# A change to a kernel

A Trainium2 kernel in raw Bass. Each change is traced through the code before it is run; then its result is given, and at the end why.

## The inputs

From the reference program:

~~~python
D_MODEL = 1024
BATCH = 1
SEQ = 1024
DEPTH = 1
GLA_HEADS = 4
GLA_KEY_DIM = D_MODEL // 2
GLA_VALUE_DIM = D_MODEL
GLA_HEAD_K = GLA_KEY_DIM // GLA_HEADS
GLA_HEAD_V = GLA_VALUE_DIM // GLA_HEADS
GATE_RANK = 16
GATE_NORMALIZER = 16.0
CHUNK = 64
POOL_GROUPS = 4
POOL_WIDTH = D_MODEL // 2
POOL_GROUP_W = POOL_WIDTH // POOL_GROUPS
POOL_OUT_GROUP_W = D_MODEL // POOL_GROUPS
POOL_WINDOWS = (2, 4, 8, 16)
N_BRANCHES = 2
D_FF = -(-8 * D_MODEL // (3 * 256)) * 256
IN_WIDTH = 2 * GLA_KEY_DIM + 2 * GLA_VALUE_DIM + 2 * GATE_RANK + POOL_WIDTH + N_BRANCHES * D_MODEL
EPS = 1e-6
ML_HEADS = 4
ML_QK = 64
ML_V = 128
ML_CONV = 4
ML_CHUNK = 64
MLA_HEADS = 8
MLA_NOPE = 64
MLA_ROPE = 32
MLA_V = 64
MLA_Q_RANK = 256
MLA_KV_RANK = 128
ROPE_THETA = 10000.0
Q_BLOCK = 128
D_FF_2 = 4 * D_MODEL
ML_WIDTH = ML_HEADS * ML_V
MLA_WIDTH = MLA_HEADS * MLA_V
MIX_WIDTH = ML_WIDTH + MLA_WIDTH
QK_COLS = 2 * ML_HEADS * ML_QK
GATE_COLS = 2 * ML_HEADS
_drawn_inputs = setup_inputs
def setup_inputs(seed=0):
    out = dict(first_inputs(seed))
    for name, value in second_inputs(seed + 1).items():
        if name != "x":
            out[name + "_2"] = value
    return out
def setup_inputs(seed=0):
    import zlib
    import numpy as np
    out = dict(_drawn_inputs(seed))
    spreads = {}
    factors = {'b_decay_fwd': 3.6,
     'b_decay_bwd': 3.493,
     'conv_b_2': 23.009,
     'q_norm_2': 6.955,
     'kv_norm_2': 4.3,
     'ml_head_norm_2': 8.0}
    for name, (base, spread) in spreads.items():
        noise = np.random.default_rng([zlib.crc32(name.encode()), seed]).standard_normal(out[name].shape)
        drawn = base * np.exp(spread * noise) if base else spread * noise
        out[name] = jnp.asarray(drawn.astype(out[name].dtype))
    for name, factor in factors.items():
        out[name] = (out[name] * factor).astype(out[name].dtype)
    return out
~~~

## The kernel

This version passes the check below. Parts that the changes do not touch are left out, as marked.

~~~python
import itertools
from contextlib import ExitStack
import concourse.bass as bass
from concourse import mybir
ALU = mybir.AluOpType
ACT = mybir.ActivationFunctionType
AX = mybir.AxisListType
F32 = mybir.dt.float32
F32R = mybir.dt.float32r
I32 = mybir.dt.int32
BF16 = mybir.dt.bfloat16
P = 128
# ... lines 13 to 15 left out
HALF = 512
EPS = 1e-6
GH = 4
# ... lines 19 to 21 left out
BIG = 3.0e38
VEC_ROWS = [("norm_mix", 8), ("gla_norm", 8), ("pool_scale", 8), ("norm_ffn", 8), ("norm_final", 8),
            ("norm_pre_mix_2", 8), ("norm_post_mix_2", 8), ("norm_pre_mlp_2", 8),
            ("b_decay_fwd", 4), ("b_decay_bwd", 4), ("conv_w_2", 16),
            ("conv_b_2", 4), ("ml_head_norm_2", 4), ("q_norm_2", 2), ("kv_norm_2", 1)]
VEC = {}
NVEC = 0
for _name, _n in VEC_ROWS:
    VEC[_name] = NVEC
    NVEC += _n
# ... lines 32 to 38 stand in the diff
U_IN2 = U_WO + KT
N_IN2 = 17
U_QKV = U_IN2 + N_IN2
U_WO2 = U_QKV + 16
U_END = U_WO2 + 2 + 2 * (KT - 2)
NORMS = [("mix", 0), ("ffn", 8), ("final", 8), ("mix2", 0), ("post_mix", 8),
         ("post_mix_b", 6), ("mlp", 0), ("post_mlp", 8)]
NORM_AT = {}
SQ_BASE = {}
_b = 0
for _i, (_name, _n) in enumerate(NORMS):
    NORM_AT[_name] = _i
# ... lines 51 to 57 stand in the diff
IN_END = (0, 1, 2, 3, 5, 4, 6)
IN_FIRST = (0, 3, 1, 2, 4, 5, 6)
IN_SEQ = [(p, r) for p in range(N_INP) for r in (IN_FIRST if p == 0 else IN_END if p == IN_LAST else IN_ORDER)]
IN_AT = {pr: m for m, pr in enumerate(IN_SEQ)}
N_IN_SEQ = len(IN_SEQ)
IN_OUTS = ("22", "11", "21", "12")
def in_posts(p, r):
    if p == 0 and r in (2, 3):
        return ("u3", "22", "22s") if r == 2 else ()
    return {1: ("u2",), 2: ("u3",), 3: ("22", "22s"), 4: ("11",), 5: ("21", "21s"), 6: ("12", "12s")}.get(r, ())
# ... lines 68 to 115 left out
    for first, versions, at, free in ((0, (1, 2, 3), [order.index(r) for r in range(7)], 7),
                                      (P2, (4, 5, 6, 7), [5, 1, 2, 0, 4, 3, 6], 7)):
# ... lines 118 to 137 left out
def nth(u):
    return u // 2 + 1
class Step:
    def __init__(self, c, s=0, i=0):
        self.c, self.s, self.i = c, s, i
    def __add__(self, k):
        return Step(self.c + k, self.s, self.i)
    def times(self, m, plus=0):
        v = self.c * m + plus
        return self.i * (self.s * m) + v if self.s else v
    @property
    def par(self):
        return self.c % 2
    def nth(self, plus=0):
        v = self.c // 2 + 1 + plus
        return self.i * (self.s // 2) + v if self.s else v
    def landed(self):
        return self.i * (8 * self.s) + LANDED[self.c] if self.s else LANDED[self.c]
SEMS = ("in_sum in_hi in_lo in_product in_first in_post t_fresh t_gained "
# ... lines 157 to 159 left out
        "o_ready o_sum o_stored z_log vtok_ready e_ready sc_fwd kdtok_ready osq_ready r_silu o_rstd o_hi "
        "rmask_ready z_min la_ready b_step dec_ready qk_weighted sc_tile state_step o_norm o_gate "
# ... lines 162 to 170 left out
PAIRED = ("half_ready o_back gab_loaded  r_stored stored unit_out w_landed x_back x1_spilled").split()
LATER = {"sw_sum": ("z_log", 24), "sw_hi": ("e_ready", 32), "sw_lo": ("state_step", 56),
         "s_product": ("kv_ready", 16), "s_first": ("kdtok_ready", 8), "s_post": ("qk_weighted", 32),
         "s_pre": ("b_step", 24), "b_hi": ("vtok_ready", 8), "b_lo": ("la_ready", 8), "t_made": ("dec_ready", 8),
         "t_hi": ("osq_ready", 8), "t_lo": ("z_min", 8), "h_floor": ("o_norm", 2 * GH), "h_square": ("gates_sig", 16),
# ... lines 176 to 182 left out
         "kt_turned": ("yb_scaled", 8), "kw_made": ("o_sum", GH), "u_made": ("lat_sum", 4),
         "latent_hi": ("in_hi", N_IN_SEQ),
         "latent_lo": ("in_lo", N_IN_SEQ),
         "q_copied": ("in_first", N_INP),
         "q_a": ("in_sum", 4 * N_INP),
         "mixm_hi": ("in_product", N_IN_SEQ),
# ... lines 189 to 191 left out
         "pt_high_out": ("z_ready", 2 * GH),
# ... lines 193 to 206 left out
def two_block_kernel(nc, A, out):
# ... lines 208 to 211 left out
    w_in = A["w_in"][0].rearrange("(k p) n -> p k n", p=P)
# ... lines 213 to 239 left out
    with ctx:
        def sb(name, shape, dt=F32, c=ctx):
            return c.enter_context(nc.sbuf_tensor(name, shape, dt))
        S = {n: ctx.enter_context(nc.semaphore(n)) for n in SEMS}
# ... lines 244 to 264 left out
        whi = sb("w_hi_t", [P, 2, KT * P], F32R)
        wlo = sb("w_lo_t", [P, 2, KT * P], F32R)
# ... lines 267 to 319 left out
        def at(name, shape, kb, dt=F32):
            return nc.alloc_sbuf_tensor_at(name, shape, dt, offset=LEFT + int(kb * KB))
        LEFT = 16512
        R0 = 75.5
        ophi = [at(f"op_hi{r}", [P, 4, HALF], R0 + 16 * r, F32R) for r in range(8)]
        oplo = [at(f"op_lo{r}", [P, 4, HALF], R0 + 16 * r + 8, F32R) for r in range(8)]
        fresh = [at(f"op_raw{r}", [P, 4, HALF], R0 + 16 * r + 8) for r in range(8)]
        ophi3 = [at(f"op3_hi{r}", [P, 3, HALF], R0 + 16 * r, F32R) for r in range(8)]
        oplo3 = [at(f"op3_lo{r}", [P, 3, HALF], R0 + 16 * r + 6, F32R) for r in range(8)]
        fresh3 = [at(f"op3_raw{r}", [P, 3, HALF], R0 + 16 * r + 6) for r in range(8)]
        first_block = at("first_block", [P, 4, HALF], R0 + 112)
        s4_first, p6_first = at("sw_sum4", [P, 4 * P], R0 + 98), at("s_p6", [P, HALF], R0 + 112)
# ... lines 332 to 335 left out
        sums_at = {0: (68, R0 + 122, R0 + 120), 1: (R0 + 112, R0 + 114, R0 + 116),
                   P2: (R0 + 120, R0 + 122, R0 + 124), None: (64, 66, 68)}
        wsums_ = {q: [at(f"sw_sum{q}_{i}", [P, 4 * P], kb) for i, kb in enumerate(kbs)] for q, kbs in sums_at.items()}
        first_, u2a, u2b, u3_ = [at(f"s_{n}", [P, HALF], kb) for n, kb in
                                 (("p0", R0 + 128), ("u2", R0 + 130), ("u2_of_1", R0 + 118), ("u3", 70))]
# ... lines 341 to 345 left out
        sqa, sqb_, ssqA, ssqB = [at(n, [P, T], R0 + kb) for n, kb in
                                 (("sq_a", 32), ("sq_b", 36), ("sq_sum_a", 40), ("sq_sum_b", 28))]
        raw_in2, whi_in2, wlo_in2 = (at("w_raw_in2", [P, KT * P], R0 + 12), at("w_hi_in2", [P, KT * P], R0 + 60, F32R),
                                     at("w_lo_in2", [P, KT * P], R0 + 44, F32R))
        g1hi, g1lo = at("g1hi", [P, KT, T], R0 + 64, F32R), at("g1lo", [P, KT, T], R0 + 96, F32R)
        negg = emcol[:, 0:KT]
        gain_row, sqe = at("gain_rows", [P, T], R0), at("sq_end", [P, T], R0 + 4)
        x3_ring = [at(f"x_by_token{i}", [P, T], R0 + kb) for i, kb in enumerate((8, 12, 64, 68))]
        ylast = at("y_last", [P, 2, T], R0 + 48)
        mask_row = at("mask_row", [P, T], R0 + 128)
# ... lines 356 to 362 left out
        def load_unit(sp, u, src, nk=KT, parts=None):
# ... lines 364 to 378 left out
        def split_head(pool, h, i):
            u, nk, s = head_unit(h, i)
            r, hi, lo = raw[:, u.par, s], whi[:, u.par, s], wlo[:, u.par, s]
# ... lines 382 to 388 left out
            pool.tensor_tensor(hi, r, ones[:, 0:1].to_broadcast([P, nk * P]), ALU.mult).then_inc(S["w_hi"], 1)
            pool.wait_ge(S["w_hi"], u.times(1, 1))
            pool.tensor_tensor(lo, r, hi.bitcast(F32), ALU.subtract).then_inc(S["w_split"], 1)
        def head_weights(h, i):
            u, nk, s = head_unit(h, i)
            return whi[:, u.par, s], wlo[:, u.par, s]
        def split_unit(pool, u, nk=KT, pieces=1):
# ... lines 396 to 404 left out
            for s in cuts:
                ins = pool.tensor_tensor(wlo[:, u.par, s], raw[:, u.par, s], whi[:, u.par, s].bitcast(F32), ALU.subtract)
# ... lines 407 to 411 left out
        def split_lo(pool, u):
            pool.wait_ge(S["w_hi"], u.times(1, 1))
            pool.tensor_tensor(wlo[:, u.par, :], raw[:, u.par, :], whi[:, u.par, :].bitcast(F32), ALU.subtract)\
                .then_inc(S["w_split"], 1)
        def mm_unit(pe, u, xhi, xlo, nk=KT, wait_k=None, pair=None, to=None, ks=None, w=None, begin=True, end=True,
                    halves=(0, 1), back=-1):
            pe.wait_ge(S["w_split"], u.times(1, 1))
            if pair is not None:
                pe.wait_ge(S["unit_out"][(u.c - 1) % 2], nth(u.c - 1))
            elif u.c >= 2:
                pe.wait_ge(S["unit_out"][u.par], u.nth(back))
            out = PS[u.par if pair is None else pair] if to is None else to
            ks = ks or tuple(range(nk))
            hi, lo = w or (whi[:, u.par, :], wlo[:, u.par, :])
# ... lines 426 to 442 left out
        def norm_add(dve, name, k, src=None):
            m = SQ_BASE[name] + k
            sq = stage[:, m % 2, :] if src is None else src
# ... lines 446 to 504 left out
        def stores_before(u, first, before):
            f = first if first % 2 == u.par else first + 1
            return u.nth(-(f // 2 + 1) + before[u.par])
        def store_dve(dve, u, first, before, pair=None):
# ... lines 509 to 512 left out
            dve.tensor_tensor(stage[:, u.par, :], PS[u.par if pair is None else pair][:, :], rstd[:, :],
                              ALU.mult).then_inc(S["unit_out"][u.par], 1)
        def store_act(act, u, dst):
            act.wait_ge(S["unit_out"][u.par], u.nth())
            act.dma_start(dst, stage[:, u.par, :]).then_inc(S["stored"][u.par], 16)
        BEFORE_MIDS = (IN_STORED // 16, IN_STORED // 16)
        B2 = tuple(n + (N_IN - 3) // 2 for n in BEFORE_MIDS)
# ... lines 520 to 617 left out
        LR0 = 3072
        REST0 = LR0 + 32
        def part(t, i, j):
            return t[:, 4 * i:4 * i + 4, j * HALF:(j + 1) * HALF]
        xin = at("xin", [P, C, T], R0 + 16)
        squares = [at(f"x_squares{i}", [P, T], R0 + kb)[:, :] for i, kb in enumerate((0, 4, 8, 12, 56, 60))]
        squares += [ssq[:, :], rstd[:, :]]
        raw_lr = at("w_raw_lr", [P, KT * 32], R0 + 49)
        w_lr = at("w_lr", [P, HALF], R0 + 50, F32R)[:, :].rearrange("p (k c) -> p k c", k=KT)
        vrow = at("vrow", [P, P], R0 + 53)
# ... lines 628 to 668 left out
        def lr_load(sp):
            sp.dma_start(raw_lr.rearrange("p (k c) -> p k c", k=KT), w_in[:, :, LR0:LR0 + 32])\
# ... lines 671 to 696 left out
        thi, tlo = ophi[:4], oplo[:4]
        t1, t2, t3, t4 = fresh[0], fresh[3], fresh[2], fresh[3]
        def piece(k, j):
            return acc[:, k, j * HALF:(j + 1) * HALF]
        in_firsts = [piece(0, 1), piece(4, 1)]
        in_u2 = [piece(0, 0), piece(5, 0)]
        in_u3 = piece(4, 0)
        in_s1, in_s2, in_s3 = piece(2, 1), piece(3, 1), piece(5, 1)
        in_out = [dict(zip(IN_OUTS, (piece(2, 0), piece(3, 0), piece(1, 0), piece(1, 1)))),
                  dict(zip(IN_OUTS, (piece(6, 0), piece(7, 0), piece(7, 1), piece(6, 1))))]
        in_raw = [raw[:, :, :].rearrange("p i (k c) -> p i k c", k=KT),
                  stage[:, :, :].rearrange("p i (k c) -> p i k c", k=KT)]
        w_end = [at("w_hi_end", [P, HALF], 8, F32R), at("w_lo_end", [P, HALF], 12, F32R)]
        def side(p):
            return (p + 1) % 2
        def in_bank(p, r):
            return PS[2 * side(p) + (r in (1, 2, 5))][:, (r in (2, 5, 3, 6)) * HALF:(r in (2, 5, 3, 6)) * HALF + HALF]
        def in_ring(t, m):
            if m == N_IN_SEQ - 1:
                return w_end[t is wlo][:, :]
            return t[:, 1 - m % 4 // 2, m % 2 * HALF:m % 2 * HALF + HALF]
        def in_landed(p):
            return S["w_landed"][side(p)], 16 + 32 * (p // 2 + 1)
        def in_blocks(p):
            t = in_raw[side(p)]
            return [t[:, i, k:k + 4, :].rearrange("p k c -> p (k c)") for i in (0, 1) for k in (0, 4)]
        def in_block(p, r):
            a11, a12, a21, a22 = in_blocks(p)
            return (a11, in_s2, in_s3, in_s1, a12, a22, in_s2)[r]
        def in_single_load(sp, i):
            u = Step(U_IN + 1 + i)
            c = IN_SINGLE[i]
            sp.dma_start(raw[:, i, :].rearrange("p (k c) -> p k c", k=KT), w_in[:, :, c * P:(c + 1) * P])\
# ... lines 730 to 733 left out
            dve.tensor_copy(whi[:, u.par, :], raw[:, 0, :]).then_inc(S["w_hi"], 2)
# ... lines 735 to 738 left out
        def in_single_lo(dve, i):
            u = Step(U_IN + 1 + i)
            dve.wait_ge(S["w_hi"], u.c + 1)
            dve.tensor_tensor(wlo[:, u.par, :], raw[:, i, :], whi[:, u.par, :].bitcast(F32), ALU.subtract)\
               .then_inc(S["w_split"], 2 - i)
        def single_tile(pe, i, k, halves):
            u = Step(U_IN + 1 + i)
            wh, wl = [t[:, u.par, k * P:(k + 1) * P] for t in (whi, wlo)]
# ... lines 747 to 767 left out
        def in_single_out(dve, i):
# ... lines 769 to 776 left out
            ins.then_inc(S["unit_out"][u.par], 1)
        def in_single_store(sp, i):
            u = Step(U_IN + 1 + i)
            sp.wait_ge(S["unit_out"][u.par], u.nth())
            for b in range(2):
                sp.dma_start(proj[IN_SINGLE[i] * P:(IN_SINGLE[i] + 1) * P, b * HALF:(b + 1) * HALF],
                             in_out[0][IN_OUTS[2 * i + b]]).then_inc(S["stored"][0], 16)
        def in_pair_load(sp, p):
            if p < 2:
                sp.wait_ge(S["w_split"], U_IN + 2 + p)
# ... lines 787 to 793 stand in the diff
            i, j = int(what[0]) - 1, int(what[1]) - 1
            c = IN_PAIRS[p][i]
            sp.dma_start(proj[c * P:(c + 1) * P, j * HALF:(j + 1) * HALF], in_out[side(p)][what])\
              .then_inc(S["stored"][side(p)], 16)
        def in_sp(sp):
            in_pair_load(sp, 1)
            in_single_store(sp, 0)
            in_single_store(sp, 1)
            for p in range(N_INP):
                if p == 4:
# ... lines 804 to 807 left out
                outs = ("21", "11", "12") if p == IN_LAST else ("11", "21", "12")
                in_store(sp, p, outs[0])
                if p == IN_LAST - 1:
                    sp.wait_ge(S["in_lo"], IN_AT[p, 6] + 1)
                    sp.wait_ge(*in_landed(IN_LAST))
                    for u in (MID0, MID0 + 1):
# ... lines 814 to 816 left out
                if p == IN_LAST - 1:
# ... lines 818 to 820 left out
        def in_sum(pool, p, which):
            a11, a12, a21, a22 = in_blocks(p)
            if which == 1:
                pool.wait_ge(*in_landed(p))
                if p:
                    pool.wait_ge(S["in_lo"], IN_AT[p - 1, 3] + 1)
# ... lines 827 to 829 left out
            elif which == 2:
                pool.wait_ge(S["in_sum"], IN_SUM[p, 1])
                if p:
                    pool.wait_ge(S["in_lo"], IN_AT[p - 1, 6] + 1)
                pool.tensor_tensor(in_s2, in_s1, a11, ALU.subtract).then_inc(S["in_sum"], 1)
            elif which == 3:
                if p == 0:
                    pool.wait_ge(S["t_fresh"], 2)
                else:
                    pool.wait_ge(S["in_lo"], IN_AT[p - 1, 2] + 1)
                pool.tensor_tensor(in_s3, a21, a11, ALU.subtract).then_inc(S["in_sum"], 1)
            else:
                pool.wait_ge(S["in_sum"], IN_SUM[p, 2])
                pool.wait_ge(S["in_lo"], IN_AT[p, 1] + 1)
                pool.tensor_tensor(in_s2, a12, in_s2, ALU.subtract).then_inc(S["in_sum"], 1)
        def in_hi(act, m):
            p, r = IN_SEQ[m]
            act.wait_ge(*in_landed(p))
            if r in IN_SUM_OF:
                act.wait_ge(S["in_sum"], IN_SUM[p, IN_SUM_OF[r]])
            if m >= 4:
                act.wait_ge(S["in_product"], m - 3)
            else:
                act.wait_ge(S["unit_done"], U_IN + 2 + m // 2)
            if m == N_IN_SEQ - 1:
                act.wait_ge(S["stored"][0], IN_STORED)
            act.activation(in_ring(whi, m), in_block(p, r), ACT.Copy).then_inc(S["in_hi"], 1)
        def in_lo(eng, m):
            eng.wait_ge(S["in_hi"], m + 1)
            eng.tensor_tensor(in_ring(wlo, m), in_block(*IN_SEQ[m]), in_ring(whi, m).bitcast(F32), ALU.subtract)\
               .then_inc(S["in_lo"], 1)
        def in_pool(pool):
            lr_split(pool)
            pool.wait_ge(S["x_spilled"], 16)
            pool.wait_ge(S["t_fresh"], 1)
# ... lines 865 to 869 left out
        def in_product(pe, m):
# ... lines 871 to 881 left out
            if (p, r) == (0, 1):
                pe.wait_ge(S["unit_out"][0], 1)
            if (p, r) == (1, 0):
                pe.wait_ge(S["unit_out"][0], 2)
# ... lines 886 to 894 left out
            for k in range(4):
                wh, wl = in_ring(whi, m)[:, k * P:(k + 1) * P], in_ring(wlo, m)[:, k * P:(k + 1) * P]
# ... lines 897 to 899 left out
            mm.then_inc(S["in_product"], 1)
        def in_pe(pe):
# ... lines 902 to 907 left out
            for m in range(N_IN_SEQ):
                if m == IN_AT[IN_LAST, 3]:
                    pe.wait_ge(*count("lr_part", 7))
                    pe.wait_ge(S["in_post"], IN_POST[IN_LAST - 1, "12"])
                    decay(pe, 0, 0)
                in_product(pe, m)
        def in_first(act, p):
            act.wait_ge(S["in_product"], IN_AT[p, 0] + 1)
# ... lines 916 to 920 left out
            act.activation(in_firsts[side(p)], in_bank(p, 0), ACT.Copy).then_inc(S["in_first"], 1)
# ... lines 922 to 934 left out
        def in_act(act):
# ... lines 936 to 943 left out
            for m in range(N_IN_SEQ):
# ... lines 945 to 947 left out
                if m + 4 < N_IN_SEQ:
# ... lines 949 to 978 left out
        def lr_dve(dve):
            dve.wait_ge(S["unit_done"], U_IN + 2)
            dve.wait_ge(S["rstd_ready"], NORM_AT["mix"] + 1)
            dve.tensor_tensor(lrT, PS[3][0:64, :], rstd[0:64, :], ALU.mult).then_inc(S["unit_out"][0], 1)
        def in_post(dve, p, what):
            r = {"u2": 1, "u3": 2, "22": 3, "11": 4, "21": 5, "12": 6}.get(what)
            if r is None:
                t, j = in_out[side(p)][what[:2]], int(what[1]) - 1
                dve.wait_ge(S["in_post"], IN_POST[p, what[:2]])
                ins = dve.tensor_tensor(t, t, rstd[:, j * HALF:(j + 1) * HALF], ALU.mult)
            else:
                dve.wait_ge(S["in_product"], IN_AT[p, r] + 1)
                if what in IN_OUTS and p:
                    dve.wait_ge(S["stored"][side(p)], 64 * ((p + 1) // 2))
                if what == "u2":
                    dve.wait_ge(S["in_first"], p + 1)
                    ins = dve.tensor_tensor(in_u2[side(p)], in_bank(p, 1), in_firsts[side(p)], ALU.add)
                elif what == "11":
                    ins = dve.tensor_tensor(in_out[side(p)]["11"], in_bank(p, 4), rstd[:, 0:HALF], ALU.mult)
                else:
                    dve.wait_ge(S["in_post"], IN_POST[p, "u3" if what == "22" else "u2"])
                    out = in_u3 if what == "u3" else in_out[side(p)][what]
                    ins = dve.tensor_tensor(out, in_bank(p, r), in_u3 if what == "22" else in_u2[side(p)], ALU.add)
            ins.then_inc(S["in_post"], 1)
        def in_dve(dve):
# ... lines 1004 to 1018 left out
            for m in range(N_IN_SEQ):
                p, r = IN_SEQ[m]
                if p == IN_LAST and r == 4:
                    scan_mask(dve)
                    gate_min(dve, 0, 0)
                if p == IN_LAST and r == 6:
# ... lines 1025 to 1027 left out
                if m + 4 < N_IN_SEQ:
# ... lines 1029 to 1032 left out
                    wup_low(dve)
                if m == 0:
                    in_single_out(dve, 1)
                if (p, r) == (2, 4):
                    dve.wait_ge(S["cols_ready"], 2)
                    dve.tensor_tensor(gg[:, :], cols[:, VEC["norm_final"]:VEC["norm_final"] + KT],
                                      cols[:, VEC["norm_pre_mix_2"]:VEC["norm_pre_mix_2"] + KT], ALU.mult)\
                       .then_inc(S["cols_ready"], 1)
        NORM16 = 1.0 / 16.0
        QSCALE = float(P) ** -0.5
# ... lines 1043 to 1056 stand in the diff
                ya_wo_unit(sp, u - N_IN)
        def decay_bank(h, d):
            return PS[1 if h == 0 else 3 - 2 * d]
        def decay(pe, h, d):
            for b in range(2):
                mm = pe.matmul(decay_bank(h, d)[:, b * HALF:(b + 1) * HALF], w_parts[:, d * HALF + h * P:d * HALF + (h + 1) * P],
                               lr_parts[:, b * HALF:(b + 1) * HALF], start=True, stop=True)
            mm.then_inc(S["z_ready"], 1)
        def scan_mask(dve):
            dve.wait_ge(S["cols_ready"], 2)
            dve.wait_ge(S["x_spilled"], 16)
            dve.wait_ge(S["in_post"], IN_POST[IN_LAST, "22"])
# ... lines 1069 to 1072 left out
        def gate_min(dve, h, d):
            n = 2 * h + d
            dve.wait_ge(S["z_log"], 3 * n + 1)
            if n == 0:
                dve.wait_ge(S["in_product"], IN_AT[IN_LAST, 5] + 1)
            else:
                dve.wait_ge(S["qk_weighted"], 4 * n)
            dve.tensor_scalar(mn[:, :], decay_bank(h, d)[:, :], col("b_decay_bwd" if d else "b_decay_fwd", h), 0.0,
                              ALU.add, ALU.min).then_inc(S["z_min"], 1)
        def gate_scan(dve, h, d):
            n = 2 * h + d
            dve.wait_ge(S["z_log"], 3 * n + 3)
            dve.wait_ge(S["z_min"], n + 1)
# ... lines 1086 to 1100 left out
        def gla_sp(sp):
# ... lines 1102 to 1111 left out
            for i in range(2):
                sp.wait_ge(S["stored"][i], IN_STORED)
            gate(0)
            for h in range(GH):
                for i in range(MIDS):
                    u = Step(MID0 + MIDS * h + i)
                    if h == GH - 1 and i == MIDS - 1:
                        sp.wait_ge(S["o_lo"], 1)
                        sp.dma_start(ub, proj[25 * P:26 * P, :]).then_inc(S["u_loaded"], 16)
                    sp.wait_ge(S["unit_out"][u.par], u.nth())
# ... lines 1122 to 1130 stand in the diff
                        for k in range(6):
                            sp.dma_start(oback[k], o_d[k * P:(k + 1) * P, :]).then_inc(S["o_back"][k // 5], 16)
                if h < GH - 1:
                    gate(h + 1)
        def mid_pool(pool):
            for u in range(MID0, N_IN):
                if u < MID0 + 2:
                    pool.wait_ge(S["in_product"], N_IN_SEQ - 3 if u == MID0 else N_IN_SEQ)
                if u == MID0 + 1:
                    pool.wait_ge(S["b_step"], 1)
                split_unit(pool, Step(u))
        def wup_pool(pool):
            pool.memset(wup[:, :, :], 0.0).then_inc(S["wup_zero"], 1)
        def wup_again(pool):
            pool.wait_ge(*count("lr_part", 2))
            pool.memset(wup[0:64, :, :], 0.0).then_inc(S["wup_zero"], 1)
        lr_parts, w_parts = at("lr_parts", [P, T], 64, F32R), at("wup_parts", [P, 2 * HALF], R0 + 64, F32R)
        w_rows = wup[:, :, :].rearrange("p d n -> p (d n)")
        def lr_high(act):
            act.wait_ge(S["unit_out"][0], 1)
            act.activation(w_parts[0:64, :], lrT, ACT.Copy).then_inc(S["lr_part"], 1)
# ... lines 1152 to 1176 left out
        def gla_pe(pe):
            def z(h, d):
                if d == 0 and h:
                    pe.wait_ge(S["state_step"], 14 * h)
                if d == 1:
                    pe.wait_ge(S["sc_fwd"], h + 1)
                decay(pe, h, d)
            def turn_v(h, halves):
                pe.wait_ge(S["v_loaded"], 16 * (h + 1))
                pe.wait_ge(S["in_post"], IN_POST[IN_LAST, "12"])
                if h:
                    pe.wait_ge(S["o_gate"], 4 * h - 1)
                for half in halves:
                    if half:
                        pe.wait_ge(S["z_min"], 2 * h + 1)
                        pe.wait_ge(S["z_log"], 6 * h + 1)
                        if h:
                            pe.wait_ge(S["o_rstd"], h)
                            u = Step(MID0 + MIDS * h)
                            pe.wait_ge(S["unit_out"][u.par], u.nth())
                    for c in range(4):
                        for e in range(2):
                            tr = pe.transpose(PS[2 + half][:, c * 256 + e * P:c * 256 + (e + 1) * P],
                                              gv[:, e, (4 * half + c) * P:(4 * half + c + 1) * P], ident[:, :])
                    tr.then_inc(S["vt_ready"], 1)
            def scores(h, d):
                n = 2 * h + d
                pe.wait_ge(S["qk_weighted"], 4 * n + 3)
# ... lines 1205 to 1212 stand in the diff
                mm.then_inc(S["sc_ready"], 1)
            def turn_k(h, d):
                n = 2 * h + d
                pe.wait_ge(S["qk_weighted"], 4 * n + 4)
                pe.wait_ge(S["vtok_ready"], 2 * h + (1 if d == 0 and h else 2))
                if n:
                    pe.wait_ge(S["state_step"], 7 * n)
                for c in range(C):
                    tr = pe.transpose(PS[2][:, c * P:(c + 1) * P], kd[:, c * P:(c + 1) * P], ident[:, :])
                tr.then_inc(S["kdt_ready"], 1)
            def keys_values(h, d):
                pe.wait_ge(S["kdtok_ready"], 2 * h + d + 1)
                pe.wait_ge(S["vtok_ready"], 2 * h + 2)
                for i, c in enumerate(order(d)[:C - 1]):
                    mm = pe.matmul(PS[3 - i // 4][:, i % 4 * 256:(i % 4 + 1) * 256], kdtok[:, c, :],
                                   vtok[:, c, :], start=True, stop=True)
                    if i == 3:
                        mm.then_inc(S["kv_ready"], 1)
                mm.then_inc(S["kv_ready"], 1)
# ... lines 1232 to 1241 left out
                        if c < C - 1:
                            terms.append((St[:, 1, c, e * P:(e + 1) * P], qi[:, 1, c * P:(c + 1) * P]))
                        for i, (w, x) in enumerate(terms):
                            mm = pe.matmul(o, w, x, start=(i == 0), stop=(i == len(terms) - 1))
                    mm.then_inc(S["o_ready"], 1)
            def square_sum(h):
                pe.wait_ge(S["o_norm"], 2 * h + 1)
                if h < GH - 1:
                    pe.wait_ge(S["z_min"], 2 * h + 3)
                    pe.wait_ge(S["z_log"], 6 * h + 7)
# ... lines 1252 to 1269 stand in the diff
                scores(h, 0)
                turn_k(h, 0)
                if h:
                    turn_v(h, (1,))
# ... lines 1274 to 1284 stand in the diff
            act.activation(m2hi[:, k, :], oback[k], ACT.Copy).then_inc(S["o_hi"], 1)
        def low_o(dve, k):
            dve.wait_ge(S["o_hi"], O_ORDER.index(k) + 1)
            if k in (1, 2):
                dve.wait_ge(S["o_norm"], 2 * GH - 1)
            if k == 5:
                dve.wait_ge(S["o_lo"], O_ORDER.index(7) + 1)
            if k == 7:
                dve.wait_ge(S["o_gate"], 4 * GH)
            dve.tensor_tensor(m2lo[:, k, :], oback[k], m2hi[:, k, :].bitcast(F32), ALU.subtract)\
               .then_inc(S["o_lo"], 1)
        def gla_act(act):
# ... lines 1297 to 1301 left out
            def gate_log(h, d):
# ... lines 1303 to 1307 left out
                act.activation(lt[:, :], decay_bank(h, d)[:, :], ACT.Abs, bias=bias).then_inc(S["z_log"], 1)
                act.wait_ge(S["z_log"], 3 * n + 1)
                act.activation(lt[:, :], lt[:, :], ACT.Exp, scale=-1.0).then_inc(S["z_log"], 1)
                act.wait_ge(S["z_log"], 3 * n + 2)
                act.activation(lt[:, :], lt[:, :], ACT.Ln, bias=1.0).then_inc(S["z_log"], 1)
# ... lines 1313 to 1319 left out
            for h in range(GH):
                for d in range(2):
# ... lines 1322 to 1324 left out
                    if n == 0:
                        act.wait_ge(S["in_product"], N_IN_SEQ)
# ... lines 1327 to 1357 left out
                if h < GH - 1:
# ... lines 1359 to 1363 left out
                if h == GH - 1:
# ... lines 1365 to 1374 left out
        def gla_dve(dve):
            dve.wait_ge(S["in_post"], IN_POST[IN_LAST, "12s"])
            def evacuate(h, i):
                store_dve(dve, Step(MID0 + MIDS * h + i), MID0, BEFORE_MIDS, pair=mid_bank(h, i))
            for h in range(GH):
                for d in range(2):
                    n = 2 * h + d
                    b3, bm3 = bt[:, :].rearrange("p (c t) -> p c t", c=C), bm.rearrange("p (c t) -> p c t", c=C)
                    if d == 1:
                        gate_scan(dve, h, d)
                    if n == 0 or d == 1:
# ... lines 1386 to 1393 stand in the diff
                    dve.tensor_copy(small[:, 40:40 + C].rearrange("p (c o) -> p c o", o=1),
                                    e3[:, :, END[d]:END[d] + 1]).then_inc(S["dec_ready"], 1)
                    if h:
                        dve.wait_ge(S["o_ready"], 2 * h)
                    dve.scalar_tensor_tensor(out=qi[:, d, :], in0=gq, scalar=QSCALE, in1=Ering[0],
                                             op0=ALU.mult, op1=ALU.mult).then_inc(S["qk_weighted"], 1)
                    dve.wait_ge(S["e_ready"], m + 2)
                    if n:
                        dve.wait_ge(S["sc_ready"], n)
# ... lines 1403 to 1409 left out
                    dve.tensor_tensor(ks[:, :], gk, Ering[0], ALU.mult).then_inc(S["qk_weighted"], 1)
                    if d == 0:
                        evacuate(h, 0)
                    dve.wait_ge(S["e_ready"], m + 4)
                    if n:
                        dve.wait_ge(S["kdt_ready"], n)
                    if h and d == 0:
                        dve.wait_ge(S["o_stored"], 32 * h)
                    dve.tensor_tensor(kd[:, :], gk, Ering[1], ALU.mult).then_inc(S["qk_weighted"], 1)
# ... lines 1419 to 1431 stand in the diff
                        if i == 0:
                            dve.wait_ge(S["kv_ready"], 2 * n + 1)
                        if i == 4:
                            dve.wait_ge(S["kv_ready"], 2 * n + 2)
                        kv = PS[3 - i // 4][:, i % 4 * 256:(i % 4 + 1) * 256]
                        if i == 0:
                            ins = dve.tensor_copy(St[:, d, od[1], :], kv)
                        else:
                            dve.wait_ge(S["state_step"], (C - 1) * n + i)
                            ins = dve.scalar_tensor_tensor(
                                out=St[:, d, od[i + 1], :], in0=St[:, d, od[i], :],
                                scalar=small[:, 40 + od[i]:41 + od[i]], in1=kv, op0=ALU.mult, op1=ALU.add)
                        ins.then_inc(S["state_step"], 1)
                if h < GH - 1:
# ... lines 1446 to 1452 stand in the diff
                    low_o(dve, O_ORDER[0])
                if h == GH - 1:
# ... lines 1455 to 1461 stand in the diff
                for e in range(2):
                    t = o_tile[e]
                    dve.scalar_tensor_tensor(out=t, in0=PS[1 + e][:, :], scalar=col("gla_norm", 2 * h + e),
                                             in1=mn[:, :], op0=ALU.mult, op1=ALU.mult)\
                       .then_inc(S["o_gate"], 1)
# ... lines 1467 to 1473 stand in the diff
        Z0 = 8
        def ya_wo_unit(sp, j):
            w = w_ya if j < KT else w_out
            load_unit(sp, Step(U_YA + j), w[:, :, j % KT * P:(j % KT + 1) * P])
        def merge_sp(sp):
            sp.wait_ge(S["unit_done"], N_IN)
            sp.dma_start(wpool[:, :, :], A["w_pool_group"][0].rearrange("g c d -> c g d"))\
              .then_inc(S["wpool_loaded"], 16)
            all_stored(sp, ALL_IN)
            for j in range(KT):
# ... lines 1484 to 1489 left out
                if j == 0:
                    sp.wait_ge(S["o_lo"], 5)
                    sp.wait_ge(S["o_gate"], 4 * GH)
# ... lines 1493 to 1502 left out
        def merge_pe(pe):
            def ya(j):
                u = Step(U_YA + j)
                if j == 0:
                    pe.wait_ge(S["unit_out"][par(N_IN - 1)], nth(N_IN - 1))
                if j == 1:
                    pe.wait_ge(S["o_gate"], 4 * GH - 3)
                mm_unit(pe, u, m2hi, m2lo, to=ya_bank(j), ks=O_ORDER if j == 0 else None,
                        wait_k=(lambda k: pe.wait_ge(S["o_lo"], O_ORDER.index(k) + 1)) if j == 0 else None)
            def yb(j):
                pe.wait_ge(S["wpool_loaded"], 16)
                pe.wait_ge(S["pooled_ready"], j // 2 + 1)
                if j == 0:
                    pe.wait_ge(S["o_rstd"], GH)
                if j == 1:
                    pe.wait_ge(S["o_gate"], 4 * GH - 1)
# ... lines 1519 to 1532 left out
        def merge_act(act):
            for k in O_ORDER[5:]:
                act.wait_ge(S["o_gate"], 4 * GH - (2 if k == 6 else 0))
# ... lines 1536 to 1546 left out
        def merge_dve(dve):
# ... lines 1548 to 1550 left out
            dve.wait_ge(S["z_ready"], 2 * GH)
# ... lines 1552 to 1583 left out
            for j in range(KT):
# ... lines 1585 to 1588 left out
                dve.tensor_tensor(a, ya_bank(j)[:, :], a, ALU.mult).then_inc(S["unit_out"][u.par], 1)
# ... lines 1590 to 1597 left out
                dve.wait_ge(S["unit_out"][u.par], u.nth())
# ... lines 1599 to 1620 left out
        def x1_spill(sp, k):
            u = Step(U_WO + k)
            sp.wait_ge(S["unit_out"][u.par], u.nth())
# ... lines 1624 to 1643 left out
        def wo_act(act):
            for k in range(KT):
# ... lines 1646 to 1649 left out
                act.wait_ge(S["unit_out"][u.par], u.nth())
# ... lines 1651 to 1662 left out
                elif k < KT - 1:
# ... lines 1664 to 1677 left out
        def add_dve(dve, u, j, ps):
            dve.wait_ge(S["unit_done"], u.times(1, 1))
            dve.tensor_tensor(acc[:, j, :], ps[:, :], acc[:, j, :], ALU.add)\
               .then_inc(S["unit_out"][u.par], 1)
# ... lines 1682 to 1796 left out
        def f1_pe(pe):
# ... lines 1798 to 1800 left out
            for i in range(2):
                pe.wait_ge(S["unit_out"][(u + i).par], (u + i).nth())
# ... lines 1803 to 2047 left out
        def in2_copy(act):
# ... lines 2049 to 2051 left out
            act.activation(stage[:, u.par, :], PS[u.par][:, :], ACT.Copy).then_inc(S["unit_out"][u.par], 1)
        def in2_scaled(dve):
            u = Step(U_IN2)
            dve.wait_ge(S["unit_out"][u.par], u.nth())
# ... lines 2056 to 2351 left out
        turned_p = [at(f"p_turned{n}", [P, T], kb)[:, :] for n, kb in enumerate((R0, R0 + 32, R0 + 4, R0 + 36, 32, 36))]
# ... lines 2353 to 2377 left out
        def mla_act(act):
            act.wait_ge(S["unit_done"], U_QKV)
            act.wait_ge(S["cs_moved"], 1)
            for h in range(8):
# ... lines 2382 to 2392 left out
                act.activation(VTH[RP, :], PS[uk.par][RP, :], ACT.Copy).then_inc(S["unit_out"][uk.par], 1)
# ... lines 2394 to 2426 left out
        def place_free(eng, n):
            if USED_BY[n] is not None:
                eng.wait_ge(S["pv_ready"], USED_BY[n] + 1)
            elif n >= SIX:
                eng.wait_ge(S["w_split"], U_WO2 + 2)
        LOW_OUT = list(itertools.accumulate(int(cuts(n)[0] is not None) for n in range(64)))
        HIGH_OUT = list(itertools.accumulate(int(cuts(n)[1] is not None) for n in range(64)))
        PIECES = list(itertools.accumulate(sum(c is not None for c in cuts(n)) for n in range(64)))
        def low_copy(act, n):
            s = cuts(n)[0]
            if s is None:
                return
            act.wait_ge(S["pt_ready"], PIECES[n] - (cuts(n)[1] is not None))
            place_free(act, n)
            act.activation(turned_p[PLACE_OF[n]][:, s], PS[2][:, s], ACT.Copy).then_inc(S["pt_out"], 1)
        def high_copy(dve, n):
            s = cuts(n)[1]
            if s is None:
# ... lines 2445 to 2451 left out
        e_row = at("inverse_sums", [P, P], R0 + 62)[0:8, :]
        e_rows = at("inverse_sums_by_row", [P, HALF], R0 + 30)[:, :]
# ... lines 2454 to 2468 left out
        def mla_dve(dve):
# ... lines 2470 to 2473 left out
            for h in range(8):
# ... lines 2475 to 2483 left out
                dve.tensor_tensor(x4[RO, 1, :], q[SW, :], ROT[SW, :], ALU.mult).then_inc(S["unit_out"][uq.par], 1)
                dve.wait_ge(S["unit_out"][uq.par], uq.nth())
# ... lines 2486 to 2528 left out
        def mla_pe(pe):
            def turn_values(h):
                uk = Step(U_QKV + 2 * h + 1)
                pe.wait_ge(S["unit_out"][uk.par], uk.nth())
# ... lines 2533 to 2549 left out
            def scores(n):
                h, i = NQ[n]
                N = (i + 1) * P
                if i == 0:
                    pe.wait_ge(S["q_rope"], h + 1)
                if n >= 2:
                    pe.wait_ge(S["s_stat"], n - 1)
                for b in range(0, N, HALF):
                    w = min(HALF, N - b)
                    mm = pe.matmul(PS[n % 2][:, b:b + w], qT[0:96, h, i * P:(i + 1) * P],
                                   kT[0:96, h, b:b + w], start=True, stop=True)
                mm.then_inc(S["s_ready"], 1)
            def turn(n):
# ... lines 2563 to 2567 left out
                for low in (True, False):
                    if cuts(n)[not low] is None:
# ... lines 2570 to 2601 left out
            pe.wait_ge(S["unit_out"][par(U_QKV)], Step(U_QKV + 12).nth())
            pe.wait_ge(S["kr_copied"], 16)
            scores(0)
            turn_values(7)
            pe.wait_ge(S["unit_out"][par(U_QKV + 1)], Step(U_QKV + 15).nth())
            scores(1)
            pe.wait_ge(S["unit_out"][par(U_QKV)], Step(U_QKV + 14).nth())
            for n in range(64):
                if n + 2 < 64:
                    scores(n + 2)
# ... lines 2612 to 2616 left out
                elif n > SIX and n % 4 == 1:
# ... lines 2618 to 2625 left out
        logs = [at(f"log_weights{h}", [P, T], R0 + kb)[:, :] for h, kb in enumerate((8, 40, 12, 44))]
        qw_rows, qw = [acc[:, 4, :], acc[:, 5, :]], [acc[:, h, :] for h in range(4)]
        vTm = [kT[:, h, :] for h in range(4)]
        vtok2 = at("v_by_token", [P, 4, C, E1], R0 + 80)
        kw = [at(f"weighted_keys{h}", [P, NU, 64], R0 + kb) for h, kb in enumerate((128, 130, 0, 2))]
        state = [at(f"state{a}", [P, NU, E1], 24 + 4 * a) for a in range(2)]
        num = [at(f"numerators{i}", [P, C, E1], R0 + 64 + 4.25 * i) for i in range(2)]
        hsq = [at("num_squares", [P, C, P], R0 + 72.5)[:, :, :], by_tile(acc[:, 0, :])]
        hn = [at("h_mixed0", [P, T], 24)[:, :], at("h_mixed1", [P, T], R0 + 128)[:, :]]
        omT = [at(f"out_gate{h}", [P, T], R0 + kb)[:, :] for h, kb in enumerate((32, 36, 100, 104))]
# ... lines 2636 to 2931 left out
        def turn_out(pe, h):
# ... lines 2933 to 2935 left out
            elif h == 1:
# ... lines 2937 to 2964 left out
        xrh = [at("x_back_first", [P, KT, HALF], R0 + 112), at("x_back_last", [P, KT, HALF], R0 + 96)]
        sq_ring = [[at(f"sq_first{i}", [P, HALF], R0 + 128 + 2 * i) for i in range(2)],
                   [at(f"sq_last{i}", [P, HALF], R0 + 48 + 2 * i) for i in range(2)]]
        xt = [[stage[:, i, HALF:T] for i in range(2)],
              [at(f"x_turned{i}", [P, HALF], R0 + kb)[:, :] for i, kb in enumerate((32, 34, 36, 38, 52, 54, 0, 126))]]
# ... lines 2970 to 3044 left out
        def wo2_act(act):
            def tile(n):
# ... lines 3047 to 3051 left out
                if t is None:
# ... lines 3053 to 3059 left out
                act.activation(acc[:, j, a], PS[u.par][:, a], ACT.Copy, scale=col("norm_post_mix_2", j))\
                   .then_inc(S["unit_out"][u.par], 1)
# ... lines 3062 to 3246 left out
        def pair_weights(sp, p):
# ... lines 3248 to 3250 left out
            elif p >= 2 and p not in (P2, P2 + 1):
# ... lines 3252 to 3257 left out
            for i, c0 in enumerate(cols_):
                sp.dma_start(raw_of(p)[:, i, :, :], w[:, k0:k0 + 2 * n, c0:c0 + P])\
# ... lines 3260 to 3268 left out
        def weight_sums(pool, p, which):
# ... lines 3270 to 3279 left out
            elif which == 2:
# ... lines 3281 to 3287 left out
            elif p == P2:
# ... lines 3289 to 3336 left out
        def operand_ready(pe, p, r):
# ... lines 3338 to 3340 left out
            elif r in (0, 4) or p < P2 and r == 6:
                pe.wait_ge(*(count if p < P2 else count2)("b_lo", {0: 4, 4: 8, 6: 12}[r]))
            elif p < P2:
                pe.wait_ge(*count("t_lo", {3: 4, 1: 8, 2: 12, 5: 16}[r]))
            elif p > P2:
                pe.wait_ge(*count2("t_lo", PARTED.index(r) + 1))
            elif r == 6:
# ... lines 3348 to 3454 left out
        def operand_load(sp, w, r):
            c = w - 1 if w < 4 else w - 4
            first = LAST[w] + 1
            if r == 0:
# ... lines 3459 to 3465 left out
                elif w == 1:
# ... lines 3467 to 3472 left out
            elif r in DOWN_BLOCK:
# ... lines 3474 to 3606 left out
        def f2_pe(pe):
            for i in range(2):
                u = U_END - 2 + i
                pe.wait_ge(S["unit_out"][par(u)], nth(u))
# ... lines 3611 to 3873 left out
        def end_row(dve, e, h=None):
            a = slice(0, T) if h is None else HT[h]
# ... lines 3876 to 3886 left out
        def row_store(sp, n, e, a=slice(0, T)):
# ... lines 3888 to 4027 left out
~~~

## The check

Each version is built for the chip and then run in the instruction-level simulator with its race detector on. The run must end, and the outputs must be finite and agree with the reference within bounds. A version can fail by a data race, a semaphore race, a deadlock, NaN or inf, wrong values, a read of memory that it has not written, or a refusal by the build. The simulator fills memory that was never written with NaN and refuses most reads of bytes that still belong to an earlier tile. The race detector takes semaphore waits and drains, with what follows from them, as order. Queue order serves between TensorE's matmuls and transposes, except in the row-tile case below; on another engine it does not order a compute instruction's write after an earlier compute instruction's read, whatever the distance. It also counts as data races, when nothing orders them, two engines on one PSUM bank and 32-partition quadrant, reads included; two matmuls from different row tiles of one tiling mode into one bank and quadrant; and two Pool instructions in which different Q7 cores both read or both write the same 16 partitions, the cores being counted from each operand's start partition. A wait on an engine's compute instruction covers its earlier compute instructions. Most reads of SBUF or PSUM bytes last written under another tensor's name are refused, padding included.

## Change 1, to the kernel above

~~~diff
--- before.py
+++ after.py
@@ -32,7 +32,7 @@
 F1 = D_FF // P
 F2 = D_FF2 // P
 U_IN = 0
-N_IN = 23
+N_IN = 19
 N_PROJ = 45
 U_YA = U_IN + N_IN
 U_WO = U_YA + KT
@@ -51,7 +51,7 @@
     SQ_BASE[_name] = _b
     _b += _n
 IN_ALL = [t for h in range(GH) for t in ((h, 4 + h), (8 + 2 * h, 9 + 2 * h), (16 + 2 * h, 17 + 2 * h))]
-IN_SINGLE, IN_PAIRS = IN_ALL[0], IN_ALL[1:]
+IN_SINGLE, IN_PAIRS = IN_ALL[0], IN_ALL[1:6] + [(25, 26), (27, 28)] + IN_ALL[6:]
 N_INP = len(IN_PAIRS)
 IN_LAST = N_INP - 1
 IN_ORDER = (0, 1, 2, 3, 4, 5, 6)
@@ -787,7 +787,8 @@
             else:
                 sp.wait_ge(S["in_lo"], IN_AT[p - 2, 6] + 1)
             for i, c in enumerate(IN_PAIRS[p]):
-                sp.dma_start(in_raw[side(p)][:, i, :, :], w_in[:, :, c * P:(c + 1) * P])\
+                c0 = c * P if c * P < LR0 else REST0 + (c - 25) * P
+                sp.dma_start(in_raw[side(p)][:, i, :, :], w_in[:, :, c0:c0 + P])\
                   .then_inc(S["w_landed"][side(p)], 16)
         def in_store(sp, p, what):
             sp.wait_ge(S["in_post"], IN_POST[p, what if what == "11" else what + "s"])
@@ -1043,14 +1044,14 @@
         MID, END = (63, 64), (P - 1, 0)
         Ering = [lt[:, :], mn[:, :]]
         MID0 = 3
-        MID_ROW = 22
+        MID_ROW = 26
         MIDS = (N_IN - MID0) // GH
         def order(d):
             return list(range(C)) if d == 0 else list(range(C - 1, -1, -1))
         def mid_bank(h, i):
-            return 1 if i == 1 else 3 if h and i == 0 else 0
+            return 3 if h and i == 0 else 0
         def mid_weights(sp, u):
-            c0 = REST0 + (u - MID0) * P
+            c0 = REST0 + (u - MID0 + 4) * P
             if u < N_IN:
                 load_unit(sp, Step(u), w_in[:, :, c0:c0 + P])
             else:
@@ -1122,9 +1123,9 @@
                     sp.dma_start(proj[(MID_ROW + u.c) * P:(MID_ROW + u.c + 1) * P, :], stage[:, u.par, :])\
                       .then_inc(S["stored"][u.par], 16)
                     mid_weights(sp, u.c + 2)
-                    if i == 2 and h < GH - 1:
+                    if i == 1 and h < GH - 1:
                         qkv(h + 1)
-                    if i == 2 and h == GH - 1:
+                    if i == 1 and h == GH - 1:
                         sp.wait_ge(S["qk_weighted"], 8 * GH)
                         sp.wait_ge(S["vt_ready"], 2 * GH)
                         sp.wait_ge(S["o_stored"], 32 * (GH - 1))
@@ -1205,8 +1206,8 @@
                 if d == 0 and h:
                     pe.wait_ge(S["o_gate"], 4 * h - 3)
                 if d == 1:
-                    u = Step(MID0 + MIDS * h + 1)
-                    pe.wait_ge(S["unit_out"][u.par], u.nth())
+                    pe.wait_ge(S["z_min"], 2 * h + 2)
+                    pe.wait_ge(S["z_log"], 6 * h + 4)
                 for c in range(C):
                     mm = pe.matmul(PS[1][:, c * P:(c + 1) * P], ks[:, c * P:(c + 1) * P],
                                    qs[:, c * P:(c + 1) * P], start=True, stop=True)
@@ -1252,18 +1253,17 @@
                 spread_sums(pe, 3, mn).then_inc(S["o_sum"], 1)
             def mid_unit(h, i, amid=None):
                 u = Step(MID0 + MIDS * h + i)
-                if i == 1:
-                    pe.wait_ge(S["z_min"], 2 * h + 2)
-                    pe.wait_ge(S["z_log"], 6 * h + 4)
-                elif i == 0 and h:
+                if i == 0 and h:
                     pe.wait_ge(S["o_rstd"], h)
-                elif i != 2 or h:
-                    v = Step(u.c - (3 if i == 2 else 1))
+                else:
+                    v = Step(u.c - (2 if i == 1 and h else 1))
                     pe.wait_ge(S["unit_out"][v.par], v.nth())
                 mm_unit(pe, u, h1hi, h1lo, to=PS[mid_bank(h, i)], wait_k=amid)
-            def second_scores(h):
-                scores(h, 1)
-                turn_k(h, 1)
+            def amid_second(h, k):
+                if k == 2:
+                    keys_values(h, 1)
+                if k == 6 and h < GH - 1:
+                    z(h + 1, 0)
             for h in range(GH):
                 mid_unit(h, 0)
                 turn_v(h, (0,) if h else (0, 1))
@@ -1274,11 +1274,11 @@
                 z(h, 1)
                 keys_values(h, 0)
                 mid_unit(h, 1)
-                mid_unit(h, 2, lambda k: second_scores(h) if k == 6 else None)
-                keys_values(h, 1)
-                mid_unit(h, 3, lambda k: z(h + 1, 0) if k == 4 and h < GH - 1 else None)
+                scores(h, 1)
+                turn_k(h, 1)
+                mid_unit(h, 2, lambda k: amid_second(h, k))
                 output(h)
-                mid_unit(h, 4, lambda k: square_sum(h) if k == 3 else None)
+                mid_unit(h, 3, lambda k: square_sum(h) if k == 3 else None)
         def high_o(act, k):
             if k < 6:
                 act.wait_ge(S["o_back"][k // 5], 16 if k == 5 else 80)
@@ -1386,8 +1386,6 @@
                         gate_middle(dve, h, d)
                     if d == 0:
                         dve.wait_ge(S["qk_loaded"], 32 * (h + 1))
-                    if d == 1:
-                        evacuate(h, 1)
                     m = 4 * n
                     dve.wait_ge(S["e_ready"], m + 1)
                     e3 = Ering[0].rearrange("p (c t) -> p c t", c=C)
@@ -1419,13 +1417,13 @@
                     if d == 0:
                         gate_min(dve, h, 1)
                     if d == 1:
+                        evacuate(h, 1)
                         dve.wait_ge(S["sc_ready"], n + 1)
                         dve.wait_ge(S["sc_fwd"], h + 1)
                         dve.copy_predicated(
                             sct[:, :, :],
                             maskb[:, :].bitcast(I32).rearrange("p (o s) -> p o s", o=1).to_broadcast([P, C, P]),
                             PS[1][:, :].rearrange("p (c s) -> p c s", c=C)).then_inc(S["sc_tile"], 1)
-                        evacuate(h, 2)
                     od = order(d)
                     dve.wait_ge(S["dec_ready"], n + 1)
                     for i in range(C - 1):
@@ -1446,7 +1444,7 @@
                     gate_min(dve, h + 1, 0)
                     gate_scan(dve, h + 1, 0)
                     gate_middle(dve, h + 1, 0)
-                evacuate(h, 3)
+                evacuate(h, 2)
                 dve.wait_ge(S["osq_ready"], 2 * h + 2)
                 dve.tensor_tensor(mn[:, :], qs[:, :], ks[:, :], ALU.add).then_inc(S["o_norm"], 1)
                 if h == GH - 1:
@@ -1455,7 +1453,7 @@
                     for k in O_ORDER[1:5]:
                         low_o(dve, k)
                 if h == GH - 1:
-                    evacuate(h, 4)
+                    evacuate(h, 3)
                 dve.wait_ge(S["o_rstd"], h + 1)
                 dve.wait_ge(S["r_silu"], h + 1)
                 dve.wait_ge(S["kdt_ready"], 2 * h + 2)
@@ -1467,7 +1465,7 @@
                     dve.wait_ge(S["o_gate"], 2 * (2 * h + e + 1) - 1)
                     dve.tensor_tensor(t, t, gr[:, e, :], ALU.mult).then_inc(S["o_gate"], 1)
                 if h < GH - 1:
-                    evacuate(h, 4)
+                    evacuate(h, 3)
         ub, csb, pooled = acc[:, 0, :], acc[:, 1:3, :].rearrange("p a t -> p (a t)"), acc[:, 3, :]
         gab = [(acc[:, 4, :], acc[:, 6, :]), (acc[:, 5, :], acc[:, 7, :])]
         ones_row = ssq
~~~

### Trace

1. Hunks in order.
- `N_IN` goes from 23 to 19, which shifts `U_YA` and every later unit base by 4.
- `IN_PAIRS` gains (25,26) and (27,28) after five pairs, so `N_INP` is 13 and `IN_LAST` is 12.
- `in_pair_load` gets a column address `c0`.
- `MID_ROW` is 26, `MIDS` becomes 16//4 = 4, `mid_bank` loses bank 1, and `mid_weights` skips 4 tiles.
- `gla_sp` does its `qkv` and `oback` loads at i == 1.
- `scores` waits on `z_min`/`z_log` for d == 1.
- `mid_unit` gets new waits, and the PE order around it changes.
- DVE moves `evacuate(h, 1)` later and renumbers the others.

2. Does every projection row get written once, with the right columns? IN_ALL covers rows 0..23. Pairs 5 and 6 cover 25..28. Middle units u = 3..18 store to rows 26+u = 29..44, which ends exactly at N_PROJ = 45.
- Row 25 reads `REST0 + 0`, and row 28 reads `REST0 + 3*P`.
- Row 23 has 23*128 = 2944 < 3072, so it keeps `c * P`.
- u = 3 loads `REST0 + 4*P`, matching row 29. u = 18 loads tile 19, matching row 44.
- `REST0` is assigned before `in_pair_load` is defined. Addresses and rows agree.

3. Pair ring parity. `side(p) = (p+1)%2`: IN_LAST was 10 and is now 12, side 1 both times, so the last pair still uses stage and PS[2]/PS[3]. Pair 11 uses raw and PS[0]/PS[1].
- Stores on side 0: two single units give 4, and p = 1,3,...,11 gives 6*4 = 24, total 28.
- Stores on side 1: p = 0,2,...,12 gives 7*4 = 28. One `IN_STORED` of 448 serves both. Its definition is left out; before the change both sides had 24.
- `in_post` waits for 64*((p+1)//2). For p = 5 that is 192: the singles' 64 plus p = 1 and 3. For p = 12 it is 384: six earlier even pairs. Both are exact.
- `in_landed(12)` is 16+32*7 = 240, and p = 11 gives 208. They follow the formula. The `LANDED` table is left out, so its new values cannot be read.
- The printed LATER limits use N_INP and N_IN_SEQ where they concern this phase.

4. Does inserting pairs break an early load of a head? The first five pairs are head 0's remaining two and head 1's three, unchanged. Heads 2 and 3 come two pairs later, and `gla_sp` waits `IN_STORED` on both sides before its loop, ahead of their loads.

5. Middle unit parity: u(h,i) = 3+4h+i, so i = 0,2 are odd and i = 1,3 even. `stores_before` for u = 3 gives nth 2, minus 2, plus 28 = 28; u = 18 gives 10-3+28 = 35, the seven earlier even units plus 28. B2 adds (19-3)//2 = 8 per parity, and units 3..17 odd and 4..18 even are 8 each.

6. Bank 0 reuse. Can a middle unit overwrite an unevacuated one?
- h = 0, i = 0: v = unit 2, `unit_out[0]` >= 2.
- h = 0, i = 1: v = unit 3, which is the earlier bank 0 unit.
- h = 1, i = 0 goes to PS[3] after `o_rstd` >= 1, once the square sums there are consumed.
- h = 1, i = 1 is unit 8: v = 6, the (0,3) unit, the last user of bank 0.
- i = 2 waits for i = 1, and i = 3 for i = 2, both in bank 0.
- h = 3 gives units 15..18 with the same relation. Each predecessor is named.
`evacuate` uses `mid_bank(h, i)`, so it reads the same bank.

7. PS[1]. z(h,1) writes it; `gate_min` and the ACT Abs read it. For n = 2h+1 those finish at z_min 2h+2 and z_log 3n+1 = 6h+4. `scores(h, 1)` now waits exactly these. For h = 0: 2 and 4. For h = 3: 8 and 22. The old middle unit in bank 1 is gone, so its evacuation wait is no longer owed. The DVE read by `copy_predicated` waits `sc_ready` n+1. The waits inside `output` are left out, but DVE does that copy before the state steps.

8. PS[2] and PS[3] in the new order. `turn_k(h,1)` waits `state_step` 7n, which frees both banks from `keys_values(h,0)`. `keys_values(h,1)` at k == 2 waits `kdtok_ready` 2h+2, so the transposed keys in PS[2] have been read.
At k == 6, z(h+1,0) waits `state_step` 14(h+1) before writing PS[3]; for h = 0 that is 14. Square sums in PS[3] wait z_min 2h+3 and z_log 6h+7, the readers of that z. These run in the middle of the accumulation of unit (h,2), the square sums in that of unit (h,3), but in other banks, so that group's bits in bank 0 survive.

9. Is there a cycle between PE and DVE? For h = 0, PE runs unit 3, values, scores and keys, z(0,1), keys_values(0,0), then unit 4, which needs unit 3's evacuation. DVE does `evacuate(0, 0)` after ks for d = 0, with only `unit_done` needed from PE. DVE in d = 1 now reaches qi, ks and kd without needing unit 4, then `evacuate(0, 1)`; PE issued unit 4 before scores(0,1).
- Unit 5 needs unit 4's evacuation, which stands before the `sc_ready` wait. PE has already issued scores(0,1) and turn_k(0,1), and their inputs came earlier from DVE.
- At k = 2, keys_values(0,1) feeds state steps; DVE is no longer at `evacuate(h, 2)` there. Had that evacuation stayed before the steps, z at k = 6 would wait on steps behind it; it is now after `gate_middle(h+1, 0)`.
- `gate_min(1,0)` needs z(1,0), issued at k = 6. Then `evacuate(0, 2)` frees unit 6, whose k = 3 needs o_norm 2h+1, issued right after by DVE once osq is ready from output(0), which PE issued before unit 6.
- Middle trip h = 1: unit 8 needs unit 6's evacuation, last in DVE's h = 0 trip, and unit 7 comes after `o_rstd` 1. Both precede.
- Last trip h = 3: z is skipped, and `evacuate(3, 3)` follows low_o 1..4, whose sources come from `oback`.
No cycle appears.

10. SP. At i == 1 for h = 3 it waits qk_weighted 32, vt_ready 8 and o_stored 96. The evacuation of unit (3,1) is after kd of n = 7, so 32 is already met. DVE passed o_stored 96 at h = 3, d = 0. None depends on a later SP store.
The earlier `qkv(h+1)` overwrites gq, gk, gv. DVE's last uses of gq and gk precede `evacuate(h, 1)`. PE's reads of gv end in vt_ready 2(h+1), whose result gates the vtok wait in turn_k and earlier in keys_values(h,0), before unit (h,1). So even the unit_out wait covers them. The body of `qkv` is left out.

11. Weight ring: unit u+2 is loaded after u is stored; u = 17 loads unit 19 = U_YA, j = 0, and u = 18 loads j = 1. `ub` from row 25 is read at i == MIDS-1 after o_lo 1, issued after `evacuate(3, 2)`, the unit SP waited on before. Row 25 now lands in the pair phase, covered by `IN_STORED`.

12. Later phases: every unit base shifts by 4, an even amount, so parity of banks, stage and weight slots holds, and `nth(N_IN - 1)` = nth(18) = 10 matches unit 18. No buffer is added, so space is unchanged.

13. Weighing: no fault is found in printed lines. The riskiest new access is unit (h,1) in bank 0, closed by `v = Step(u.c - (2 if i == 1 and h else 1))`; next is the early scores in PS[1], closed by the `z_min`/`z_log` waits. What remains is the left-out tables (`LANDED`, `IN_STORED`) and `output`. The forecast is a pass.

Verdict before the run: it passes the check (chance of passing: 83 in 100).

### Result

The version failed with a data race.

~~~text
RaceCondition: Single-core race (core 0)
WRITE(w_hi_t) without proper synchronization with prior op READ(w_hi_t) which is PE instruction #1256, but this WRITE is only synchronized with PE instructions through #1254.
Prior Instruction I-8412 :  PE Matmult out=[dt.float32@ps3_set+512:[[1024, 128], [1, 512]]] in=[dt.float32r@op_lo3_60_set:[[2048, 128], [1, 512]], dt.float32r@w_hi_t_set+1024:[[2048, 128], [1, 128]]] start_tensor_calc=False stop_tensor_calc=False tile_size=(128, 128) tile_position=(0, 0) 
Current Instruction I-1531 :  PL TensorTensor wait:S[unit_done]>=2 out=[dt.float32r@w_hi_t_set+1024:[[2048, 128], [1, 1024]]] in=[dt.float32@w_raw_set+1024:[[2048, 128], [1, 1024]], dt.float32@ones_set:[[128, 128], [0, 1024]]] op=AluOpType.mult  update:S[w_hi]++1
~~~

## Trying a fix

The message sets Pool's write of all 1024 columns of `whi` slot 1 (`w_hi_t_set+1024`), the hi half of `split_unit` for unit `MID0` = 3, against a matmul that still reads that slot's first 128 columns. The matmul writes `ps3_set+512`, which is `in_bank(12, 5)`. `IN_END` puts r = 5 fifth, so m = 84 + 4 = 88. `in_ring` gives slot 1 to m % 4 of 0 or 1. With 11 pairs `N_IN_SEQ` was 77, slot 1 was last read at m = 73, and `N_IN_SEQ - 3` = 74 covered it. The longer `IN_PAIRS` makes it 91: slot 1 is now read by m = 88 and 89, but the wait of 88 covers only m = 0..87. The last product, m = 90, reads `w_end`. The repair must wait for 90 products, in `mid_pool`, where the slot is taken over; unit 4 already waits for all.

~~~diff
--- before.py
+++ after.py
@@ -1137,5 +1137,5 @@
             for u in range(MID0, N_IN):
                 if u < MID0 + 2:
-                    pool.wait_ge(S["in_product"], N_IN_SEQ - 3 if u == MID0 else N_IN_SEQ)
+                    pool.wait_ge(S["in_product"], N_IN_SEQ - 1 if u == MID0 else N_IN_SEQ)
                 if u == MID0 + 1:
                     pool.wait_ge(S["b_step"], 1)
~~~

A wait for 90 products covers m = 88 and 89, the last readers of slot 1 in both `whi` and `wlo`. It should not close a cycle: those products precede unit 3 on PE and need nothing that `mid_pool` makes. No count or space changes. The remaining risk is a second fault hidden behind this race, in the left-out `LANDED`, `IN_STORED` or `output`, or in the reordered middle units; the printed waits there hold on recount. Chance of passing: 80 in 100.

The patched version passed the check.

The run confirms the cause and shows no second fault, so the waits in `output` and the left-out tables gave no trouble; the patched version was not run on a chip. The patch cures the race and adds no more order than slot 1 needs. It gives up two products of overlap between Pool's split of unit 3 and PE. Unit 4's unchanged wait for all 91 is longer than slot 0 needs: its last reader is m = 87.

## Why change 1 failed

The rule is that a slot of a ring may be rewritten only after its last reader, and queue order on PE does not hold back Pool. Here the ring is the one of `in_ring`, whose places repeat every four products, and the hand-over of slot 1 is the wait in `mid_pool`. Before the change `N_IN_SEQ - 3` gave exactly the count that covers the last reader of slot 1, because the length was 1 modulo 4; at 3 modulo 4 it falls two short.

The Trainium skill's architecture overview calls unsynchronised access to the same memory by independent engines a real hazard, so a chip could multiply by unit 3's weights (not run).

The trace in hindsight. Step 3 is headed "Pair ring parity" but computes only `side(p)`, stores and landings. It never evaluates `return t[:, 1 - m % 4 // 2, m % 2 * HALF:m % 2 * HALF + HALF]`. Step 11 treats the weight ring only as "unit u+2 is loaded after u is stored", and no step visits the printed `mid_pool` wait `N_IN_SEQ - 3 if u == MID0 else N_IN_SEQ`.

Step 12 relied on an even shift: "parity of banks, stage and weight slots holds". That is true of units, but the product ring has period 4 and its length grew by 14, which is 2 modulo 4, so the order in which the two slots fall free was swapped. Step 13 consequently named the wrong riskiest access. The recounts of stores and landings in step 3 stand, and the patched version passes with the middle units ordered as steps 6 to 9 describe.

To carry over. When a change alters the length of a sequence that walks a ring, evaluate the slot index of its last few entries modulo the ring's period, and compare it with every wait that hands those slots to the next phase as "length minus a constant".
